# A change to a kernel

A Trainium2 kernel in raw Bass. Each change is traced through the code before it is run; then its result is given, and at the end why.

## The inputs

From the reference program:

~~~python
D_MODEL = 1024
BATCH = 1
SEQ = 1024
DEPTH = 1
DEC_BATCH = 8
DEC_SEQ = 1
PAST_LEN = 256
PAGE_SIZE = 128
SSM_INNER = 2 * D_MODEL
SSM_HEAD_DIM = 64
SSM_HEADS = SSM_INNER // SSM_HEAD_DIM
SSM_GROUPS = 4
SSM_STATE = 128
SSM_CONV = 4
SSM_CHUNK = 128
SSM_GN = SSM_GROUPS * SSM_STATE
SSM_CONV_DIM = SSM_INNER + 2 * SSM_GN
ATTN_HEAD_DIM = 64
ATTN_HEADS = D_MODEL // ATTN_HEAD_DIM
ATTN_KV_HEADS = 4
ATTN_WIDTH = ATTN_HEADS * ATTN_HEAD_DIM
IDX_HEADS = 4
IDX_DIM = 64
IDX_WEIGHT_SCALE = IDX_HEADS ** -0.5 * IDX_DIM ** -0.5
TOPK_MAX = 256
Q_BLOCK = 128
ROPE_THETA = 10000.0
FFN_HIDDEN = ((8 * D_MODEL + 3 * 256 - 1) // (3 * 256)) * 256
NORM_EPS = 1e-6
IN_SPLITS = (SSM_INNER, SSM_INNER, SSM_GN, SSM_GN, SSM_HEADS,
             ATTN_WIDTH, ATTN_KV_HEADS * ATTN_HEAD_DIM, ATTN_KV_HEADS * ATTN_HEAD_DIM,
             IDX_HEADS * IDX_DIM, IDX_DIM, IDX_HEADS, D_MODEL, D_MODEL)
IN_DIM = sum(IN_SPLITS)
kernel_name = 'ssd_dsa_gated_hybrid_step'
~~~

The reference program's inputs, by name, type and shape:

~~~text
x_prompt: float32 [1, 1024, 1024]
x_sample: float32 [8, 1, 1024]
cache_k: float32 [1, 20, 128, 4, 64]
cache_v: float32 [1, 20, 128, 4, 64]
cache_kidx: float32 [1, 20, 128, 64]
state_conv: float32 [1, 8, 3, 3072]
state_ssm: float32 [1, 8, 32, 64, 128]
page_table: int32 [8, 2]
c_prompt: float32 [1, 1024]
c_sample: float32 [8, 1024]
w_ada: float32 [1, 1024, 6144]
b_ada: float32 [1, 6144]
norm1_g: float32 [1, 1024]
w_in: float32 [1, 1024, 9060]
conv_w: float32 [1, 4, 3072]
conv_b: float32 [1, 3072]
dt_bias: float32 [1, 32]
a_log: float32 [1, 32]
d_skip: float32 [1, 32]
ssm_norm_g: float32 [1, 2048]
w_proj_ssm: float32 [1, 2048, 1024]
w_proj_attn: float32 [1, 1024, 1024]
w_out: float32 [1, 1024, 1024]
norm2_g: float32 [1, 1024]
w_ffn_in: float32 [1, 1024, 5632]
w_ffn_out: float32 [1, 2816, 1024]
final_g: float32 [1024]
~~~

## The kernel

This version passes the check below. Parts that the changes do not touch are left out, as marked.

~~~python
from contextlib import ExitStack
import concourse.bass as bass
from concourse import mybir
F32 = mybir.dt.float32
F32R = mybir.dt.float32r
I32 = mybir.dt.int32
BF16 = mybir.dt.bfloat16
ALU = mybir.AluOpType
ACT = mybir.ActivationFunctionType
AX = mybir.AxisListType
P = 128
D = 1024
SEQ, DEC = 1024, 8
NT = SEQ + DEC
TT = SEQ // P
KB = D // P
TC, CW = 3, NT // 3
EPS = 1e-6
INNER, HEADS, HD, GROUPS, NST, CONV = 2048, 32, 64, 4, 128, 4
# ... lines 20 to 25 left out
NPAGE = PAST // PAGE
SKEYS = PAST + 1
TOPK = min(256, SEQ // 4)
# ... lines 29 to 35 left out
FAR = -3.0e38
OFF = -1.0e30
# ... lines 38 to 44 left out
def weight_slabs(A):
# ... lines 46 to 48 left out
    def k8(at, n=256):
        return lambda s: s.rearrange("p (k n) -> p k n", k=KB)[:, :, at:at + n]
# ... lines 51 to 77 left out
def ring_load(K, eng, stage, used):
    first, last = K.span[stage]
    for n in range(first + RING, min(last + RING, len(K.slabs))):
        eng.wait_ge(*used(n - RING - first))
        for place, src in K.slabs[n]:
            eng.dma_start(place(K.ring[:, n % RING, :]), src).then_inc(K.landed[n % RING], 16)
def slab_of(K, n, k=KB):
    return K.ring[:, n % RING, :].rearrange("p (k n) -> p k n", k=k)
def modulation(K):
    nc, A, ps = K.nc, K.A, K.ps
    first, last = K.span["ada"]
    with ExitStack() as ctx:
        def sb(name, shape):
            return ctx.enter_context(nc.sbuf_tensor(name, shape, F32))
        c_rows = sb("c_rows", [9, D])
        c_silu = sb("c_silu", [9, D])
        cT = K.cT
        mod = sb("mod", [9, 2 * D])
        vec_rows = sb("vec_rows", [P, 2, P])
        c_in, vec_in, mod_b = K.sem("c_in"), K.sem("vec_in"), K.sem("mod_bias_in")
        silu_done, cT_ps, cT_done = K.sem("c_silu_done"), K.sem("cT_in_psum"), K.sem("cT_done")
# ... lines 99 to 105 stand in the diff
            sp.dma_start(c_rows[0:1, :], A["c_prompt"]).then_inc(c_in, 16)
            sp.dma_start(c_rows[1:9, :], A["c_sample"]).then_inc(c_in, 16)
            sp.dma_start(K.ident[:], A["k_ident"]).then_inc(K.ident_in, 16)
            for n in range(RING):
                for place, src in K.slabs[n]:
                    sp.dma_start(place(K.ring[:, n, :]), src).then_inc(K.landed[n], 16)
            sp.dma_start(mod[:, :], A["b_ada"][0, 0:2 * D].partition_broadcast(9)).then_inc(mod_b, 16)
            rows = ((0, 0, A["conv_w"][0].rearrange("i (b p) -> (i b) p", p=P), 96),
# ... lines 114 to 117 left out
            for part, r0, src, n in rows:
                sp.dma_start(vec_rows[r0:r0 + n, part, :], src).then_inc(vec_in, 16)
            for dst, name in ((K.le, "k_le"), (K.gt, "k_gt"), (K.ones, "k_ones"), (K.diag_off, "k_diag_off")):
# ... lines 121 to 130 left out
        def _(pe):
            pe.wait_ge(K.ident_in, 16)
            pe.wait_ge(silu_done, 1)
            for k in range(KB):
                mm = nc.tensor.transpose(ps[:, 7, 9 * k:9 * k + 9], c_silu[:, P * k:P * k + P], K.ident[0:9, 0:9])
            mm.then_inc(cT_ps, 1)
            pe.wait_ge(cT_done, 1)
            for n in range(first, last):
                i = n - first
                pe.wait_ge(*ring_landed(K, n))
# ... lines 141 to 147 stand in the diff
            nc.tensor.transpose(ps[:, 4, 0:120], vec_rows[0:120, 0, :], K.ident[0:120, 0:120])
            nc.tensor.transpose(ps[:, 4, 120:152], vec_rows[0:32, 1, :], K.ident[0:32, 0:32]).then_inc(vec_ps, 1)
            pe.wait_ge(summed, last - first)
            for a, part in enumerate((0, 1)):
                for k in range(KB):
                    mm = nc.tensor.transpose(ps[:, 5, (8 * a + k) * 9:(8 * a + k) * 9 + 9],
                                             mod[:, D * part + P * k:D * part + P * k + P], K.ident[0:9, 0:9])
            mm.then_inc(modT_ps, 1)
# ... lines 156 to 162 stand in the diff
                nc.vector.tensor_tensor(mod[:, 256 * i:256 * i + 256], ps[0:9, i % 2, 0:256],
                                        mod[:, 256 * i:256 * i + 256], ALU.add).then_inc(summed, 1)
            dve.wait_ge(vec_ps, 1)
            nc.vector.tensor_copy(K.vecs[:], ps[:, 4, 0:152]).then_inc(step, 1)
            dve.wait_ge(modT_ps, 1)
            nc.vector.tensor_copy(K.modT[:, 0:2].rearrange("p a k s -> p (a k s)"), ps[:, 5, 0:144]).then_inc(step, 1)
            dve.wait_ge(step, 2)
            sc = K.modT[:, 1, :, :]
            nc.vector.tensor_scalar(sc, sc, 1.0, None, ALU.add).then_inc(step, 1)
            dve.wait_ge(step, 3)
            g = K.vecs[:, 120:128].unsqueeze(2).to_broadcast([P, KB, 9])
            nc.vector.tensor_tensor(sc, sc, g, ALU.mult)
def norm_stage(K, tag, which, hT, source):
    nc, ps = K.nc, K.ps
    with ExitStack() as ctx:
        def sb(name, shape):
            return ctx.enter_context(nc.sbuf_tensor(tag + name, shape, F32))
        x = sb("x", [P, 3, D])
        xn = sb("xn", [P, 2, D])
        sq = sb("sq", [P, D])
# ... lines 183 to 187 left out
        block = ctx.enter_context(nc.Block())
# ... lines 189 to 196 left out
        def _(act):
            def square(t):
# ... lines 199 to 202 left out
                nc.scalar.activation(sq[0:r, :], x[0:r, t % 3, :], ACT.Square,
                                     accum_out=stat[0:r, 0, t:t + 1]).then_inc(squared, 1)
                act.wait_ge(mean, t + 1)
                nc.scalar.activation(stat[0:r, 2, t:t + 1], stat[0:r, 1, t:t + 1], ACT.Sqrt).then_inc(root, 1)
            def move(t):
                for h in range(2):
                    act.wait_ge(turned, 2 * t + h + 1)
                    for j in range(4):
                        k = 4 * h + j
                        mv = nc.scalar.activation(hT[:, k, P * t:P * t + P], ps[:, 2 * (t % 2) + h, P * j:P * j + P],
                                                  ACT.Identity, bias=K.modT[:, 2 * which, k, 0:1],
# ... lines 214 to 257 left out
def project(K, hT, T):
    nc, A, ps = K.nc, K.A, K.ps
# ... lines 260 to 262 left out
    with ExitStack() as ctx:
        def sb(name, shape):
            return ctx.enter_context(nc.sbuf_tensor(name, shape, F32))
# ... lines 266 to 312 left out
        def _(act):
            def rows(s):
                for t in range(9):
# ... lines 316 to 320 left out
                    nc.scalar.copy(dst, ps[0:r, (9 * s + t) % 4, 0:n]).then_inc(out_of_ps, 1)
# ... lines 322 to 381 left out
        def _(pe):
            def gemm_slab(s):
                n = first + s
                w = slab_of(K, n)
# ... lines 386 to 395 left out
            def turn_slab(s):
                for u in range(units_before[s], units_before[s + 1]):
# ... lines 398 to 400 left out
                    for j in range(4):
                        t = 4 * h + j
                        pe.wait_ge(rotated, roped_before[s] + t + 1)
                        mm = nc.tensor.transpose(ps[0:w, 4 + u % 3, P * j:P * j + P], src(t), K.ident[:])
                    mm.then_inc(turned, 1)
            gemm_slab(0)
            w = slab_of(K, first)
            for k in range(KB):
                mm = nc.tensor.matmul(ps[0:HEADS, 7, 0:DEC], w[:, k, 0:HEADS], hT[:, k, SEQ:NT],
# ... lines 410 to 415 left out
BIAS_AT = [P * i * (i + 1) // 2 for i in range(TT + 1)]
def select(K, hT, T):
    nc, A, ps = K.nc, K.A, K.ps
    first, last = K.span["gates"]
    with ExitStack() as ctx:
# ... lines 421 to 437 stand in the diff
        fill = []
# ... lines 439 to 445 stand in the diff
            order += [("index", IH * (i - 2) + h) for h in range(IH)]
# ... lines 447 to 452 stand in the diff
        @block.sync
        def _(sp):
            def used(i):
# ... lines 456 to 460 left out
        def _(pool):
            v, n = nc.gpsimd, [0]
            def link(ins):
                n[0] += 1
                ins.then_inc(score_step, 1)
# ... lines 466 to 474 stand in the diff
                    to = term[:, 0:L] if h else sc
                    v.tensor_tensor(to, relu[:, h, 0:L], w, ALU.mult).then_inc(relu_used, 1)
                    pool.wait_ge(relu_used, IH * (i - 2) + h + 1)
                    if h:
                        link(v.tensor_tensor(sc, sc, term[:, 0:L], ALU.add))
                v.tensor_tensor(sc[:, L - P:L], sc[:, L - P:L], K.diag_off[:], ALU.add).then_inc(score_done, 1)
        @block.tensor
        def _(pe):
            for kind, u in order:
                if kind == "index":
# ... lines 485 to 487 left out
                    rows = slice(HD * (h % 2), HD * (h % 2) + HD)
                    for c0 in range(0, P * (i + 1), 512):
                        n = min(512, P * (i + 1) - c0)
                        mm = nc.tensor.matmul(ps[:, 4 + 2 * (u % 2) + c0 // 512, 0:n],
                                              T.qiT[rows, h // 2, P * i:P * i + P], T.kiT[rows, c0:c0 + n],
                                              start=True, stop=True)
                    mm.then_inc(idx_ps, 1)
                else:
                    j = place[kind, u]
                    if j >= 4:
                        pe.wait_ge(*emptied(j - 4))
                    if kind == "mod":
# ... lines 500 to 507 stand in the diff
                        f, c = u // TC, u % TC
                        if u % (2 * TC) == 0:
                            pe.wait_ge(*ring_landed(K, first + 24 + f // 2))
                        w = slab_of(K, first + 24 + f // 2)
# ... lines 512 to 519 left out
                    w = slab_of(K, first + 3 * n)
# ... lines 521 to 525 left out
        def _(act):
            for kind, u in order:
                if kind == "index":
                    i, h = units[u]
                    L = P * (i + 1)
# ... lines 531 to 533 left out
                    nc.scalar.activation(relu[:, h, 0:L], ps[:, 4 + 2 * (u % 2):6 + 2 * (u % 2), :]
                                         .rearrange("p a n -> p (a n)")[:, 0:L], ACT.Relu).then_inc(relu_done, 1)
                elif kind == "xbc":
# ... lines 537 to 539 left out
                    nc.scalar.copy(xbc[:, u % 2, :], ps[:, place[kind, u] % 4, 0:CW]).then_inc(xbc_kept, 1)
                    act.wait_ge(xbc_kept, u + 1)
                    c = u % TC
                    act.dma_start(A["s_xbc"][u // TC, :, CW * c:CW * c + CW], xbc[:, u % 2, :]).then_inc(xbc_out[u % 2], 16)
                elif kind == "mod":
# ... lines 545 to 551 stand in the diff
                    n, fb, c = groups[u]
                    b = 2 * n + fb
                    act.wait_ge(gemm, u + 1)
                    if c == 0 and b >= 2:
                        act.wait_ge(sig_out[b % 2], 16 * (b // 2))
                    nc.scalar.activation(sig[:, b % 2, CW * c:CW * c + CW], ps[:, place[kind, u] % 4, 0:CW],
# ... lines 558 to 566 left out
        def _(dve):
            n = [0]
            def link(ins):
                n[0] += 1
                ins.then_inc(step, 1)
                dve.wait_ge(step, n[0])
            v = nc.vector
# ... lines 574 to 599 stand in the diff
        def sb(name, shape):
            return ctx.enter_context(nc.sbuf_tensor(name, shape, F32))
        prob = sb("prob", [P, 2, SEQ])
        probT = sb("probT", [P, 2, SEQ])
        y = sb("y", [P, 2, D])
        k_hi, k_lo = (ctx.enter_context(nc.sbuf_tensor(n, [P, KVH, SEQ], F32R)) for n in ("k_hi", "k_lo"))
        q_both = ctx.enter_context(nc.sbuf_tensor("q_both", [P, 2, AH // 2, P], F32R))
# ... lines 607 to 612 left out
        block = ctx.enter_context(nc.Block())
# ... lines 614 to 616 left out
        def chunks(i):
            L = P * (i + 1)
            if L <= 512:
                return 0, [(0, L)]
            at = P if L < 7 * P else 0
            return at, [(0, 512 - at), (512 - at, L)]
        @block.gpsimd
        def _(pool):
            half = AH // 2
            for i in range(TT):
                cols = slice(P * i, P * i + P)
# ... lines 628 to 633 left out
                for g in range(2):
# ... lines 635 to 639 left out
                    for odd in range(2):
                        own, other = slice(HD * odd, HD * odd + HD), slice(HD * (1 - odd), HD * (1 - odd) + HD)
# ... lines 642 to 644 left out
                        nc.gpsimd.tensor_copy(out[own, odd], q[own]).then_inc(q_rounded, 1)
                        pool.wait_ge(q_rounded, n + 1)
                        nc.gpsimd.tensor_tensor(out[other, odd], q[own], out[own, odd].bitcast(F32),
# ... lines 648 to 658 left out
        for e, (kind, q, _) in enumerate(events):
            seen[kind, q] = e
        def bank_free(eng, e):
            if e >= 3:
                kind, q, _ = events[e - 3]
                eng.wait_ge(t_moved if kind == "prob" else y_moved, q + 1)
        @block.tensor
        def _(pe):
            def qk_unit(n):
# ... lines 668 to 673 left out
                at, parts = chunks(i)
# ... lines 675 to 724 left out
        def _(dve):
            def logit(n):
                i = tile(n)
                L = P * (i + 1)
# ... lines 729 to 731 left out
                nc.vector.tensor_tensor_reduce(
                    out=prob[:, n % 2, 0:L], in0=ps[:, 2 * (n % 2):2 * (n % 2) + 2, :].rearrange("p a n -> p (a n)")[:, chunks(i)[0]:chunks(i)[0] + L],
                    in1=T.bias[:, BIAS_AT[i]:BIAS_AT[i] + L], scale=1.0, scalar=FAR, op0=ALU.add, op1=ALU.max,
                    accum_out=top[:, n % 2:n % 2 + 1]).then_inc(logits, 1)
# ... lines 736 to 754 left out
        def _(act):
            e = 0
            def move(upto):
                nonlocal e
                while e < upto:
                    kind, q, n = events[e]
                    if kind == "prob":
# ... lines 762 to 767 left out
                        nc.scalar.copy(probT[:, n % 2, P * b0:P * b0 + w], ps[:, 4 + e % 3, 0:w]).then_inc(t_moved, 1)
# ... lines 769 to 774 left out
            def exp(n):
                L = P * (tile(n) + 1)
# ... lines 777 to 779 left out
                nc.scalar.activation(prob[:, n % 2, 0:L], prob[:, n % 2, 0:L], ACT.Exp, bias=nbias[:, n % 2:n % 2 + 1],
                                     scale=ATT_SCALE, accum_out=total[:, n % 2:n % 2 + 1]).then_inc(probs, 1)
# ... lines 782 to 786 left out
def attend_samples(K, T):
    nc, A, ps = K.nc, K.A, K.ps
    KP = 2
    with ExitStack() as ctx:
        def sb(name, shape, dt=F32):
            return ctx.enter_context(nc.sbuf_tensor(name, shape, dt))
# ... lines 793 to 801 left out
        who, whoT = sb("who", [DEC, P]), sb("whoT", [P, DEC])
# ... lines 803 to 809 left out
        step = K.sem("sample_step")
# ... lines 811 to 818 left out
        def _(sp):
            sp.dma_start(pages[:], A["page_table"].rearrange("b j -> (b j)").unsqueeze(0)).then_inc(table_in, 16)
            sp.dma_start(who[:], A["k_who"]).then_inc(who_in, 16)
            sp.dma_start(A["s_att"].rearrange("k p n -> p k n")[:, :, 0:SEQ], T.qT[:, :, 0:SEQ]).then_inc(y_out, 16)
            sp.wait_ge(table_in, 16)
            for cache, dst, done in (("cache_kidx", ipage, i_in), ("cache_k", kpage, k_in), ("cache_v", vpage, v_in)):
                n_pool = A[cache].shape[1]
                for b in range(DEC):
                    for j in range(NPAGE):
                        at = sp.value_load(pages[0:1, NPAGE * b + j:NPAGE * b + j + 1], min_val=0, max_val=n_pool - 1)
# ... lines 829 to 832 left out
            sp.dma_start(A["s_att"].rearrange("k p n -> p k n")[:, :, SEQ:NT], T.qT[:, :, SEQ:NT]).then_inc(y_out, 16)
            sp.wait_ge(y_out, 32)
        @block.tensor
        def _(pe):
            tr, mm = nc.tensor.transpose, nc.tensor.matmul
            i8, i4 = K.ident[0:DEC, 0:DEC], K.ident[0:DEC, 0:DEC]
            pe.wait_ge(step, 1)
# ... lines 840 to 848 left out
            tr(ps[:, 0, 128:136], who[:], i8).then_inc(pe_small, 1)
# ... lines 850 to 899 left out
        def _(act):
# ... lines 901 to 914 left out
            nc.scalar.activation(sp_[:], sp_[:], ACT.Exp, bias=stat[:, 1:2], scale=ATT_SCALE,
                                 accum_out=stat[:, 2:3]).then_inc(exp_done, 1)
        @block.vector
        def _(dve):
            n = [0]
            v = nc.vector
            def link(ins):
                n[0] += 1
                ins.then_inc(step, 1)
                dve.wait_ge(step, n[0])
# ... lines 925 to 932 left out
            for p in range(KP):
                for g in range(2):
                    off = P * p + gq * (2 * p + g)
                    rows = slice(HD * g, HD * g + HD)
# ... lines 937 to 946 left out
            cur = ssc
            for r in range(STOPK // 8):
                link(v.max(s8[:], cur[:]))
                if r < STOPK // 8 - 1:
                    link(v.match_replace(swk[:], s8[:], cur[:], FAR))
                    cur = swk
            thr = s8[:, 7:8]
            link(v.tensor_scalar(swk[:], ssc[:], thr, None, ALU.is_gt, ALU.add, accum_out=scount[:, 0:1]))
            link(v.tensor_scalar(scount[:, 1:2], scount[:, 0:1], -1.0, float(STOPK), ALU.mult, ALU.add))
            link(v.tensor_scalar(seq_[:], ssc[:], thr, None, ALU.is_equal))
            link(v.tensor_tensor_scan(scu[:], K.ones[0:DEC, 0:1].to_broadcast([DEC, SKEYS]), seq_[:], 0.0, ALU.mult, ALU.add))
            link(v.scalar_tensor_tensor(scu[:], scu[:], scount[:, 1:2], seq_[:], ALU.is_le, ALU.mult))
            link(v.scalar_tensor_tensor(swk[:], swk[:], -1.0, scu[:], ALU.add, ALU.add))
            v.tensor_scalar(sbias[:], swk[:], -OFF, None, ALU.mult).then_inc(biased, 1)
# ... lines 961 to 967 left out
            v.tensor_scalar(sdiag[:], K.ident[:], sp_[:, PAST:SKEYS], None, ALU.mult).then_inc(diag_done, 1)
# ... lines 969 to 972 left out
            for p in range(KP):
                for g in range(2):
                    for odd in range(2):
                        kv = 2 * p + g
                        src = ps[HD * g:HD * g + HD, 6 + p, 0:P].rearrange("p (b k a o) -> p k a o b", k=KVH, a=2, o=2)
                        c = v.tensor_copy(T.qT[HD * odd:HD * odd + HD, 2 * kv:2 * kv + 2, SEQ:NT], src[:, kv, :, odd, :])
            c.then_inc(y_done, 1)
def steps(K, S):
    nc, A, ps = K.nc, K.A, K.ps
    NC = TT * HEADS
    W = NC + DEC
    with ExitStack() as ctx:
        def sb(name, shape):
            return ctx.enter_context(nc.sbuf_tensor(name, shape, F32))
        u, e, z, t, p = (sb("dt_" + n, [P, W]) for n in "uezts")
        a_row, a_col = sb("a_row", [P, HEADS]), sb("a_col", [HEADS, 1])
# ... lines 989 to 998 stand in the diff
        arg_ready, exp_done, a_done = K.sem("dt_arg"), K.sem("dt_exp"), K.sem("a_exp")
        dta_done, sums, decays = K.sem("dta_done"), K.sem("decay_sums"), K.sem("decays_done")
        sdec_arg, sdec, spread_ps = K.sem("sdecay_arg"), K.sem("sdecay_done"), K.sem("spread_in_psum")
        block = ctx.enter_context(nc.Block())
        @block.sync
        def _(sp):
            sp.dma_start(head_x[:], A["k_head"]).then_inc(head_in, 16)
            sp.dma_start(mod[:], A["s_mod"]).then_inc(mod_in, 16)
            sp.dma_start(mod_bias[:], A["b_ada"][0, 2 * D:6 * D].partition_broadcast(9)).then_inc(mod_in, 16)
# ... lines 1008 to 1013 left out
        def _(act):
# ... lines 1015 to 1021 left out
            for bank, dst in ((0, S.e_acs[:].rearrange("p c h -> p (c h)")), (1, d_end[:]),
                              (2, S.c_dec[:].rearrange("p c h -> p (c h)"))):
                nc.scalar.activation(dst, ps[:, bank, 0:NC], ACT.Exp).then_inc(decays, 1)
            for b in range(4):
                r, bank = P if b % 2 == 0 else DEC, 4 + 2 * (b % 2)
                act.wait_ge(gate_ps, b + 1)
                nc.scalar.copy(gate_sb[0:r, b, :], ps[0:r, bank:bank + 2, :].rearrange("p a n -> p (a n)")).then_inc(gate_done, 1)
        @block.gpsimd
        def _(pool):
# ... lines 1031 to 1050 stand in the diff
            gates(0)
            gates(1)
            pe.wait_ge(dta_done, 1)
# ... lines 1054 to 1056 left out
            nc.tensor.matmul(ps[:, 2, 0:NC], K.ones[:], dta, start=True, stop=True).then_inc(sums, 1)
# ... lines 1058 to 1064 left out
            pe.wait_ge(mod_done, 3)
# ... lines 1066 to 1069 left out
        def _(dve):
            n = [0]
            v = nc.vector
            def link(ins):
# ... lines 1074 to 1079 stand in the diff
            link(v.tensor_scalar(u[0:HEADS, NC:W], K.dtT_raw[:], K.heads_col[:, 0:1], None, ALU.add))
            v.scalar_tensor_tensor(e[:], u[:], -1.0, u[:], ALU.mult, ALU.min).then_inc(arg_ready, 1)
            dve.wait_ge(exp_done, 1)
# ... lines 1083 to 1096 left out
            v.tensor_tensor(S.dta[:], dt3, a_row[:].unsqueeze(1).to_broadcast([P, TT, HEADS]), ALU.mult).then_inc(dta_done, 1)
# ... lines 1098 to 1105 left out
            sc = K.modT[:, 3, :, :]
            v.tensor_scalar(sc, sc, 1.0, None, ALU.add).then_inc(modT_step, 1)
            dve.wait_ge(modT_step, 2)
            v.tensor_tensor(sc, sc, K.vecs[:, 128:136].unsqueeze(2).to_broadcast([P, KB, 9]), ALU.mult)
# ... lines 1110 to 1112 left out
def ssm(K, hT, S):
    nc, A, ps = K.nc, K.A, K.ps
# ... lines 1115 to 1117 left out
    with ExitStack() as ctx:
        def sb(name, shape):
            return ctx.enter_context(nc.sbuf_tensor(name, shape, F32))
        pre = sb("pre", [P, 2, PW])
        posts = sb("post", [P, 2, FBS, SEQ])
# ... lines 1123 to 1167 left out
        before = [sum(here[:c]) for c in range(TT + 1)]
# ... lines 1169 to 1177 left out
        def _(sp):
            def load_slab(g, i):
                n = slab(g, i) + RING
                if n < len(K.slabs):
                    sp.wait_ge(*((gemm, 18 * (g - 1) + 6 * (i + 1)) if i < 3 else (zs_ps, 2 * g + i - 2)))
                    for place, src in K.slabs[n]:
                        sp.dma_start(place(K.ring[:, n % RING, :]), src).then_inc(K.landed[n % RING], 16)
# ... lines 1185 to 1449 left out
        def _(act):
# ... lines 1451 to 1455 left out
            def keep(g, j):
# ... lines 1457 to 1461 left out
                a.copy(pre[:, f % 2, CONV - 1 + CW * c:CONV - 1 + CW * c + CW], ps[:, 6 + u % 2, 0:CW]).then_inc(pre_done, 1)
            def decay(g, c):
# ... lines 1464 to 1467 left out
                a.copy(xt[:], ps[:, 3, :]).then_inc(xt_done, 1)
# ... lines 1469 to 1491 left out
            def keep_final(g):
# ... lines 1493 to 1495 left out
                a.copy(fin[:].rearrange("p k n -> p (k n)"), ps[:, 4, :]).then_inc(fin_done, 1)
# ... lines 1497 to 1542 left out
        def _(dve):
            v = nc.vector
            nconv, nss, ny = [0], [0], [0]
            def link(ins, sem, count):
                count[0] += 1
                ins.then_inc(sem, 1)
                dve.wait_ge(sem, count[0])
            nconv[0] = 1
            def convolve(g, f):
# ... lines 1552 to 1560 left out
                v.tensor_copy(tail[:, f, :], src[:, SEQ:PW]).then_inc(tails, 1)
# ... lines 1562 to 1726 left out
class SplitRing:
# ... lines 1728 to 1736 left out
    def load(self, eng, n):
# ... lines 1738 to 1742 left out
        for at, src in parts:
            dst = self.raw[:, n % 2, :].rearrange("p (k n) -> p k n", n=256 if nk == KB else 512)
            w = src.shape[2]
            eng.dma_start(dst[:, 0:nk, at:at + w], src).then_inc(self.landed[n % 2], 16)
# ... lines 1747 to 1772 left out
        mm = nc.tensor.matmul(out, al, bh, start=False, stop=(i == len(terms) - 1))
    return mm
def merge(K, W, merged):
    nc, A, ps = K.nc, K.A, K.ps
# ... lines 1777 to 1779 left out
    with ExitStack() as ctx:
        def sb(name, shape, dt=F32):
            return ctx.enter_context(nc.sbuf_tensor(name, shape, dt))
# ... lines 1783 to 1785 left out
        part = sb("m_part", [P, 2, CW])
# ... lines 1787 to 1851 left out
        def _(dve):
# ... lines 1853 to 1860 left out
            for u in range(NU):
# ... lines 1862 to 1867 left out
                bank, to = ps[:, u % 8, 0:CW], merged[:, b, cols]
                dve.wait_ge(gemm, u + 1)
                if s == 0:
                    v.tensor_copy(to, bank).then_inc(freed, 1)
# ... lines 1872 to 1877 left out
                v.tensor_tensor(part[:, u % 2, :], bank, to if s == 1 else other, first_op).then_inc(freed, 1)
                dve.wait_ge(freed, u + 1)
                v.tensor_tensor(to, part[:, u % 2, :], other if s == 1 else to, second_op).then_inc(done, 1)
def project_out(K, W, merged, source):
    nc, A, ps = K.nc, K.A, K.ps
    first = W.span["out"][0]
    with ExitStack() as ctx:
        def sb(name, shape, dt=F32):
            return ctx.enter_context(nc.sbuf_tensor(name, shape, dt))
# ... lines 1887 to 1889 left out
        part = sb("o_part", [P, 2, 256])
# ... lines 1891 to 1908 left out
        def _(act):
            for t in range(9):
                nc.scalar.copy(hi[:, :, token_cols(t)], merged[:, :, token_cols(t)]).then_inc(hi_done, 1)
# ... lines 1912 to 1929 left out
        def _(dve):
# ... lines 1931 to 1939 left out
            for s in range(4):
                for t in range(9):
# ... lines 1942 to 1949 left out
                    v.tensor_tensor(x[0:r, t, cols], x[0:r, t, cols], part[0:r, u % 2, :], ALU.add).then_inc(added, 1)
def second_norm(K, W, x, hi, lo):
    nc, A, ps = K.nc, K.A, K.ps
    shift, scale = K.modT[:, 2, :, :], K.modT[:, 3, :, :]
    with ExitStack() as ctx:
        def sb(name, shape):
            return ctx.enter_context(nc.sbuf_tensor("n2" + name, shape, F32))
# ... lines 1957 to 1973 left out
        def _(act):
            def square(t):
# ... lines 1976 to 1979 left out
                nc.scalar.activation(sq[0:r, :], x[0:r, t, :], ACT.Square,
                                     accum_out=stat[0:r, 0, t:t + 1]).then_inc(squared, 1)
# ... lines 1982 to 1996 left out
        def _(dve):
            v = nc.vector
            def divide(t):
                r = rows_of(t)
                dve.wait_ge(squared, t + 1)
                v.tensor_scalar(stat[0:r, 1, t:t + 1], stat[0:r, 0, t:t + 1], 1.0 / D, EPS, ALU.mult, ALU.add).then_inc(mean, 1)
# ... lines 2003 to 2008 left out
            def part(t):
# ... lines 2010 to 2048 left out
def ffn(K, W, x, h_hi, h_lo):
    nc, A, ps = K.nc, K.A, K.ps
    first = W.span["ffn"][0]
    parts = ffn_parts()
    with ExitStack() as ctx:
        def sb(name, shape, dt=F32):
            return ctx.enter_context(nc.sbuf_tensor(name, shape, dt))
# ... lines 2056 to 2062 left out
        up, silu_done, act_done = K.sem("hidden_sums"), K.sem("silu_done"), K.sem("hidden_done")
# ... lines 2064 to 2088 left out
        def _(pe):
            n, i, d = first, 0, 0
            for f0, nf in parts:
                for f in range(nf):
                    pe.wait_ge(W.split, n + 1)
                    wh, wl = W.pair(n)
                    for c in range(TC):
# ... lines 2096 to 2102 left out
                        mm.then_inc(up, 1)
# ... lines 2104 to 2119 left out
        def _(act):
            for i in range(TC * FB):
                act.wait_ge(up, i + 1)
# ... lines 2123 to 2125 left out
            for t in range(9):
# ... lines 2127 to 2130 left out
                nc.scalar.activation(ps[0:r, 4:6, :].rearrange("p a n -> p (a n)"), x[0:r, t, :], ACT.Square,
                                     accum_out=stat[0:r, 0, t:t + 1]).then_inc(squared, 1)
# ... lines 2133 to 2135 left out
        def _(dve):
            v = nc.vector
            def final(t):
                r = rows_of(t)
                dve.wait_ge(squared, t + 1)
                v.tensor_scalar(stat[0:r, 1, t:t + 1], stat[0:r, 0, t:t + 1], 1.0 / D, EPS, ALU.mult, ALU.add).then_inc(mean, 1)
# ... lines 2142 to 2149 left out
            for f0, nf in parts:
                for f in range(nf):
                    for c in range(TC):
                        cols = slice(CW * c, CW * c + CW)
# ... lines 2154 to 2163 left out
                for h in range(2):
                    for t in range(9):
                        r, cols = rows_of(t), slice(512 * h, 512 * h + 512)
# ... lines 2167 to 2176 left out
def program(nc, A):
    K = Chip()
    K.nc, K.A = nc, A
    K.slabs, K.span = weight_slabs(A)
    A["s_sig"] = nc.dram_tensor("s_sig", (2 * KB, P, NT), F32, kind="Internal").ap()
    A["s_att"] = nc.dram_tensor("s_att", (KB, P, NT), F32, kind="Internal").ap()
# ... lines 2183 to 2189 stand in the diff
            return (into or ctx).enter_context(nc.sbuf_tensor(name, shape, F32))
        K.lent = []
        kept = lambda name: ctx.enter_context(nc.semaphore(name))
# ... lines 2193 to 2204 left out
        K.sem = lend
# ... lines 2206 to 2210 left out
        K.store_sem = stores.__getitem__
        K.ps = ctx.enter_context(nc.psum_tensor("ps", [P, 8, 512], F32))
        K.landed = [kept(f"slab_landed{i}") for i in range(RING)]
        K.ident_in, K.const_in = kept("ident_in"), kept("const_in")
# ... lines 2215 to 2221 stand in the diff
            return xp[P * t:P * t + P, :] if t < TT else xs
        with ExitStack() as first:
            K.ring = sb("ring", [P, RING, SLAB], first)
            K.le, K.gt, K.ones, K.diag_off = (sb(n, [P, P], first) for n in ("le", "gt", "ones", "diag_off"))
# ... lines 2226 to 2230 left out
            with ExitStack() as att:
                T = Chip()
# ... lines 2233 to 2235 left out
                T.q_s, T.k_s = sb("q_s", [DEC, D], att), sb("k_s", [DEC, KVH * HD], att)
                T.qi_s, T.ki_s = sb("qi_s", [DEC, IH * HD], att), sb("ki_s", [DEC, HD], att)
                T.dt_raw, T.dtT_raw = K.dt_raw, K.dtT_raw
                with ExitStack() as keys:
                    T.kT = sb("kT", [P, KVH, SEQ], keys)
                    T.bias = keys.enter_context(nc.sbuf_tensor("sel_bias", [P, BIAS_AT[TT]], BF16))
                    with ExitStack() as index:
                        T.kiT, T.qiT = sb("kiT", [P, SEQ], index), sb("qiT", [P, 2, SEQ], index)
# ... lines 2244 to 2258 left out
        with ExitStack() as second:
            W = SplitRing(K, second, lambda name: second.enter_context(nc.semaphore(name)))
# ... lines 2261 to 2264 left out
            with ExitStack() as mlp:
                x1 = sb("x1", [P, 9, D], mlp)
                h_hi, h_lo = (mlp.enter_context(nc.sbuf_tensor(n, [P, KB, NT], F32R)) for n in ("h_hi", "h_lo"))
# ... lines 2268 to 2305 left out
    arrays, A = {}, {}
# ... lines 2307 to 2310 left out
        A[name] = nc.dram_tensor(f"in_{name}", a.shape, _mybir.dt.from_np(a.dtype), kind="ExternalInput").ap()
    for name, shape in _OUTS:
        A[name] = nc.dram_tensor(f"out_{name}", shape, F32, kind="ExternalOutput").ap()
# ... lines 2314 to 2316 left out
~~~

## The check

Each version is built for the chip and then run in the instruction-level simulator with its race detector on. The run must end, and the outputs must be finite and agree with the reference within bounds. A version can fail by a data race, a semaphore race, a deadlock, NaN or inf, wrong values, a read of memory that it has not written, or a refusal by the build. The simulator fills memory that was never written with NaN and refuses most reads of bytes that still belong to an earlier tile.

## Change 1, to the kernel above

~~~diff
--- before.py
+++ after.py
@@ -99,7 +99,7 @@
         vec_ps = K.sem("vec_in_psum")
         prod, summed = K.sem("mod_product"), K.sem("mod_summed")
         modT_ps, modT_done = K.sem("modT_in_psum"), K.sem("modT_done")
-        step = K.sem("mod_vector_step")
+        step, cT_clear = K.sem("mod_vector_step"), K.sem("cT_cleared")
         block = ctx.enter_context(nc.Block())
         @block.sync
         def _(sp):
@@ -141,7 +141,7 @@
                 if i >= 2:
                     pe.wait_ge(summed, i - 1)
                 for k in range(KB):
-                    mm = nc.tensor.matmul(ps[0:9, i % 2, 0:256], cT[:, k, :], slab_of(K, n)[:, k, :],
+                    mm = nc.tensor.matmul(ps[0:9, i % 2, 0:256], cT[:, k, 0:9], slab_of(K, n)[:, k, :],
                                           start=(k == 0), stop=(k == KB - 1))
                 mm.then_inc(prod, 1)
             pe.wait_ge(vec_in, 80)
@@ -156,7 +156,9 @@
         @block.vector
         def _(dve):
             dve.wait_ge(cT_ps, 1)
-            nc.vector.tensor_copy(cT[:].rearrange("p k s -> p (k s)"), ps[:, 7, 0:72]).then_inc(cT_done, 1)
+            nc.vector.memset(cT[:], 0.0).then_inc(cT_clear, 1)
+            dve.wait_ge(cT_clear, 1)
+            nc.vector.tensor_copy(cT[:, :, 0:9], ps[:, 7, 0:72].rearrange("p (k s) -> p k s", k=KB)).then_inc(cT_done, 1)
             dve.wait_ge(mod_b, 16)
             for i in range(last - first):
                 dve.wait_ge(prod, i + 1)
@@ -421,17 +423,19 @@
         def sb(name, shape):
             return ctx.enter_context(nc.sbuf_tensor(name, shape, F32))
         relu = sb("relu", [P, IH, SEQ])
-        score, term = sb("score", [P, 2, SEQ]), sb("score_term", [P, SEQ])
-        work, eq, cum = (sb(n, [P, SEQ]) for n in ("work", "eq", "cum"))
-        top8, count = sb("top8", [P, 2, 8]), sb("count", [P, 2])
+        score, term = sb("score", [P, BIAS_AT[TT] - BIAS_AT[2]]), sb("score_term", [P, SEQ])
+        above, equal = (ctx.enter_context(nc.sbuf_tensor(n, [P, SEQ], BF16)) for n in ("above", "equal"))
+        cum = sb("cum", [P, SEQ])
+        thr, drop = (ctx.enter_context(nc.sbuf_tensor(n, [P, TT], I32)) for n in ("threshold_bits", "dropped_bit"))
+        count, room = sb("count", [P, TT]), sb("room", [P, TT])
         sig = sb("sig", [P, 2, NT])
         xbc = sb("xbc_out", [P, 2, CW])
         xbc_sum, xbc_kept, xbc_out = K.sem("xbc0_sums"), K.sem("xbc0_kept"), [K.sem(f"xbc0_stored{i}") for i in range(2)]
-        mod_new = sb("mod_new", [9, 2, 256])
+        mod_new = sb("mod_new", [P, 2, 256])
         gemm, sig_done, sig_out = K.sem("gate_sums"), K.sem("gate_sigmoids"), [K.store_sem(f"gate_out{i}") for i in range(2)]
         idx_ps, relu_done, relu_used = K.sem("index_in_psum"), K.sem("index_relus"), K.sem("index_relus_used")
         step = K.sem("select_step")
-        score_step, score_done, picked = K.sem("score_step"), K.sem("score_done"), K.sem("keys_picked")
+        score_step, score_done = K.sem("score_step"), K.sem("score_done")
         mod_sum, mod_kept, mod_out = K.sem("mod_sums"), K.sem("mod_kept"), [K.store_sem(f"mod_stored{i}") for i in range(2)]
         block = ctx.enter_context(nc.Block())
         groups = [(n, fb, c) for n in range(8) for fb in range(2) for c in range(TC)]
@@ -439,7 +443,7 @@
         for n in range(8):
             fill += [("gate", 6 * n + j) for j in range(6)] + [("mod", 2 * n + j) for j in range(2)]
         fill += [("xbc", j) for j in range(6 * TC)]
-        take = dict(zip(range(2, TT), (6, 9, 10, 12, 14, 31)))
+        take = dict(zip(range(2, TT), (2, 2, 3, 3, 4, 68)))
         units = [(i, h) for i in range(2, TT) for h in range(IH)]
         order, g = [], 0
         for i in range(2, TT):
@@ -447,6 +451,9 @@
             order += fill[g:g + take[i]]
             g += take[i]
         place = {f: j for j, f in enumerate(fill)}
+        def score_of(i):
+            at = BIAS_AT[i] - BIAS_AT[2]
+            return score[:, at:at + P * (i + 1)]
         def emptied(j):
             kind, u = fill[j]
             return {"gate": sig_done, "mod": mod_kept, "xbc": xbc_kept}[kind], u + 1
@@ -466,9 +473,7 @@
                 pool.wait_ge(score_step, n[0])
             for i in range(2, TT):
                 L = P * (i + 1)
-                sc = score[:, i % 2, 0:L]
-                if i >= 4:
-                    pool.wait_ge(picked, i - 3)
+                sc = score_of(i)
                 for h in range(IH):
                     pool.wait_ge(relu_done, IH * (i - 2) + h + 1)
                     w = T.wi[:, i, h:h + 1].to_broadcast([P, L])
@@ -500,8 +505,9 @@
                         n = first + 3 * (u // 2) + 1 + u % 2
                         pe.wait_ge(*ring_landed(K, n))
                         for k in range(KB):
-                            mm = nc.tensor.matmul(ps[0:9, j % 4, 0:256], K.cT[:, k, :], slab_of(K, n)[:, k, :],
-                                                  start=(k == 0), stop=(k == KB - 1))
+                            r = 32 * (k % 4)
+                            mm = nc.tensor.matmul(ps[r:r + 32, j % 4, 0:256], K.cT[:, k, :], slab_of(K, n)[:, k, :],
+                                                  start=(k < 4), stop=(k >= 4))
                         mm.then_inc(mod_sum, 1)
                         continue
                     if kind == "xbc":
@@ -545,7 +551,7 @@
                     act.wait_ge(mod_sum, u + 1)
                     if u >= 2:
                         act.wait_ge(mod_out[u % 2], 16 * (u // 2))
-                    nc.scalar.copy(mod_new[:, u % 2, :], ps[0:9, place[kind, u] % 4, 0:256]).then_inc(mod_kept, 1)
+                    nc.scalar.copy(mod_new[:, u % 2, :], ps[:, place[kind, u] % 4, 0:256]).then_inc(mod_kept, 1)
                     act.wait_ge(mod_kept, u + 1)
                     act.dma_start(A["s_mod"][:, 256 * u:256 * u + 256], mod_new[:, u % 2, :]).then_inc(mod_out[u % 2], 16)
                 else:
@@ -574,26 +580,38 @@
             link(v.tensor_copy(T.bias[:, 0:P], K.diag_off[:]))
             link(v.memset(T.bias[:, P:2 * P], 0.0))
             link(v.tensor_copy(T.bias[:, 2 * P:3 * P], K.diag_off[:]))
-            for i in range(2, TT):
-                L = P * (i + 1)
-                sc, wk, e, cu = score[:, i % 2, 0:L], work[:, 0:L], eq[:, 0:L], cum[:, 0:L]
-                dve.wait_ge(score_done, i - 1)
-                cur = sc
-                for r in range(TOPK // 8):
-                    m8 = top8[:, r % 2, :]
-                    link(v.max(m8, cur))
-                    if r < TOPK // 8 - 1:
-                        link(v.match_replace(wk, m8, cur, FAR))
-                        cur = wk
-                thr = m8[:, 7:8]
-                link(v.tensor_scalar(wk, sc, thr, None, ALU.is_gt, ALU.add, accum_out=count[:, 0:1]))
-                link(v.tensor_scalar(count[:, 1:2], count[:, 0:1], -1.0, float(TOPK), ALU.mult, ALU.add))
-                v.tensor_scalar(e, sc, thr, None, ALU.is_equal).then_inc(picked, 1)
-                dve.wait_ge(picked, i - 1)
-                link(v.tensor_tensor_scan(cu, K.ones[:, 0:1].to_broadcast([P, L]), e, 0.0, ALU.mult, ALU.add))
-                link(v.scalar_tensor_tensor(cu, cu, count[:, 1:2], e, ALU.is_le, ALU.mult))
-                link(v.scalar_tensor_tensor(wk, wk, -1.0, cu, ALU.add, ALU.add))
-                link(v.tensor_scalar(T.bias[:, BIAS_AT[i]:BIAS_AT[i] + L], wk, -OFF, None, ALU.mult))
+            thr_f = thr[:].bitcast(F32)
+            def tally(blocks):
+                for i in blocks:
+                    a = v.tensor_scalar(above[:, 0:P * (i + 1)], score_of(i), thr_f[:, i:i + 1], None, ALU.is_ge, ALU.add,
+                                        accum_out=count[:, i:i + 1])
+                link(a)
+            for blocks in ((2, 3, 4), (5, 6, 7)):
+                own = slice(blocks[0], blocks[-1] + 1)
+                link(v.memset(thr_f[:, own], 0.0))
+                dve.wait_ge(score_done, blocks[-1] - 1)
+                tally(blocks)
+                link(v.tensor_scalar(thr[:, own], count[:, own], TOPK - 0.5, -1.0, ALU.is_lt, ALU.mult))
+                link(v.tensor_scalar(thr[:, own], thr[:, own], 1 << 30, None, ALU.bitwise_xor))
+                for b in range(30, -1, -1):
+                    tally(blocks)
+                    link(v.tensor_scalar(drop[:, own], count[:, own], TOPK - 0.5, float(1 << b), ALU.is_lt, ALU.mult))
+                    if b:
+                        link(v.scalar_tensor_tensor(thr[:, own], drop[:, own], 1 << (b - 1), thr[:, own],
+                                                    ALU.bitwise_xor, ALU.bitwise_xor))
+                    else:
+                        link(v.tensor_tensor(thr[:, own], thr[:, own], drop[:, own], ALU.bitwise_xor))
+                for i in blocks:
+                    L = P * (i + 1)
+                    sc, t = score_of(i), thr_f[:, i:i + 1]
+                    up, e, cu = above[:, 0:L], equal[:, 0:L], cum[:, 0:L]
+                    link(v.tensor_scalar(up, sc, t, None, ALU.is_gt, ALU.add, accum_out=count[:, i:i + 1]))
+                    link(v.tensor_scalar(room[:, i:i + 1], count[:, i:i + 1], -1.0, float(TOPK), ALU.mult, ALU.add))
+                    link(v.tensor_scalar(e, sc, t, None, ALU.is_equal))
+                    link(v.tensor_tensor_scan(cu, K.ones[:, 0:1].to_broadcast([P, L]), e, 0.0, ALU.mult, ALU.add))
+                    link(v.scalar_tensor_tensor(cu, cu, room[:, i:i + 1], e, ALU.is_le, ALU.mult))
+                    link(v.scalar_tensor_tensor(cu, up, -1.0, cu, ALU.add, ALU.add))
+                    link(v.tensor_scalar(T.bias[:, BIAS_AT[i]:BIAS_AT[i] + L], cu, -OFF, None, ALU.mult))
 def attend(K, T):
     nc, ps = K.nc, K.ps
     with ExitStack() as ctx:
@@ -989,10 +1007,11 @@
         head_x = sb("head_x", [HEADS, INNER])
         spread = sb("spread", [HEADS, 17])
         d_end = sb("d_end", [P, NC])
-        mod = sb("mod3", [9, 4 * D])
+        mod = sb("mod3", [P, 4 * D])
+        who = sb("mod_who", [P, 9])
         mod_bias = sb("mod_bias", [9, 4 * D])
         gate_sb = sb("gate_sb", [P, 4, D])
-        mod_done = K.sem("mod_done")
+        mod_done, who_done = K.sem("mod_done"), K.sem("mod_who_done")
         mod_in, modT_ps, modT_step = K.sem("mod3_in"), K.sem("modT_in_psum"), K.sem("modT_step")
         gate_ps, gate_done, gate_out = K.sem("gate_in_psum"), K.sem("gate_done"), K.sem("gate_stored")
         head_in, step = K.sem("head_in"), K.sem("dt_step")
@@ -1031,20 +1050,21 @@
             pool.wait_ge(mod_in, 32)
             for c0, n in ((D, 2 * D), (0, D), (3 * D, D)):
                 cols = slice(c0, c0 + n)
-                nc.gpsimd.tensor_tensor(mod[:, cols], mod[:, cols], mod_bias[:, cols], ALU.add).then_inc(mod_done, 1)
+                nc.gpsimd.tensor_tensor(mod[0:9, cols], mod[0:9, cols], mod_bias[:, cols], ALU.add).then_inc(mod_done, 1)
         @block.tensor
         def _(pe):
             pe.wait_ge(mod_done, 1)
+            pe.wait_ge(who_done, 4)
             for a, part in enumerate((1, 2)):
                 for k in range(KB):
-                    mm = nc.tensor.transpose(ps[:, 3, 272 + (8 * a + k) * 9:272 + (8 * a + k) * 9 + 9],
-                                             mod[:, D * part + P * k:D * part + P * k + P], K.ident[0:9, 0:9])
+                    mm = nc.tensor.matmul(ps[:, 3, 272 + (8 * a + k) * 9:272 + (8 * a + k) * 9 + 9],
+                                          mod[:, D * part + P * k:D * part + P * k + P], who[:], start=True, stop=True)
             mm.then_inc(modT_ps, 1)
             def gates(b):
                 base, r, bank = (0 if b < 2 else 3 * D), (P if b % 2 == 0 else DEC), 4 + 2 * (b % 2)
-                who = K.ident[0:9, 0:1].to_broadcast([9, P]) if b % 2 == 0 else K.ident[0:9, 1:9]
+                rows = who[:, 0:1].to_broadcast([P, P]) if b % 2 == 0 else who[:, 1:9]
                 for h in range(2):
-                    mm = nc.tensor.matmul(ps[0:r, bank + h, :], who, mod[:, base + 512 * h:base + 512 * h + 512],
+                    mm = nc.tensor.matmul(ps[0:r, bank + h, :], rows, mod[:, base + 512 * h:base + 512 * h + 512],
                                           start=True, stop=True)
                 mm.then_inc(gate_ps, 1)
             pe.wait_ge(mod_done, 2)
@@ -1074,6 +1094,10 @@
                 n[0] += 1
                 ins.then_inc(step, 1)
                 dve.wait_ge(step, n[0])
+            v.tensor_copy(who[:], K.ident[:, 0:9]).then_inc(who_done, 1)
+            for q in range(1, 4):
+                dve.wait_ge(who_done, q)
+                v.tensor_tensor(who[:], who[:], K.ident[:, 32 * q:32 * q + 9], ALU.add).then_inc(who_done, 1)
             link(v.memset(u[:, NC:W], 0.0))
             link(v.tensor_tensor(u[:, 0:NC].rearrange("p (c h) -> p c h", h=HEADS), K.dt_raw[:],
                                  K.heads_row[:, 0, :].unsqueeze(1).to_broadcast([P, TT, HEADS]), ALU.add))
@@ -2183,7 +2207,7 @@
     A["s_ssm"] = nc.dram_tensor("s_ssm", (2 * KB, P, SEQ), F32, kind="Internal").ap()
     A["s_x1"] = nc.dram_tensor("s_x1", (NT, D), F32, kind="Internal").ap()
     A["s_xbc"] = nc.dram_tensor("s_xbc", (6, P, NT), F32, kind="Internal").ap()
-    A["s_mod"] = nc.dram_tensor("s_mod", (9, 4 * D), F32, kind="Internal").ap()
+    A["s_mod"] = nc.dram_tensor("s_mod", (P, 4 * D), F32, kind="Internal").ap()
     A["s_gates"] = nc.dram_tensor("s_gates", (4, P, D), F32, kind="Internal").ap()
     with ExitStack() as ctx:
         def sb(name, shape, into=None):
@@ -2215,7 +2239,7 @@
         K.ident = sb("ident", [P, P])
         K.vecs = sb("vecs", [P, 152])
         K.modT = sb("modT", [P, 4, KB, 9])
-        K.cT = sb("cT", [P, KB, 9])
+        K.cT = sb("cT", [P, KB, 32])
         K.ysT = sb("ysT", [P, INNER // P, DEC])
         xp, xs = A["x_prompt"][0], A["x_sample"][:, 0]
         def x_tile(t):
~~~

### Trace

**Step 1. Hunks in order.**
- `modulation`: new semaphore `cT_clear`. The matmul stationary becomes `cT[:, k, 0:9]`. A memset of `cT` precedes the copy out of bank 7.
- `score` becomes 4224 words; `above` and `equal` are BF16; `thr` and `drop` are I32 `[P, 8]`; `count` is widened to `[P, TT]` and `room` is added. `mod_new` has 128 partitions, and `picked` is gone.
- `take` is (2, 2, 3, 3, 4, 68). `score_of` is new.
- Pool loses its wait on `picked`.
- The mod matmul writes quadrant `32 * (k % 4)` of bank `j % 4`. ACT copies and stores 128 rows.
- The DVE top-k becomes a bit search over blocks (2,3,4), then (5,6,7).
- `steps`: `mod` is `[P, 4D]`, and `who` `[P, 9]` comes with `who_done`. The transposes become matmuls against `who`, and the gates use `who`.
- `program`: `s_mod` is `(P, 4D)` and `cT` is `[P, KB, 32]`.

**Step 2. cT.** Are columns 9 to 31 written before use? `memset(cT[:], 0.0)` increments `cT_clear`, `dve.wait_ge(cT_clear, 1)` follows, and then the copy fills `[:, :, 0:9]` from 72 columns viewed as 8 by 9. `cT_done` reaches 1 only after the copy, and PE waits for it. The ada matmul then has 9 stationary columns and a 9-partition output. The sizes agree.

**Step 3. Order and ring.** The old takes sum to 6+9+10+12+14+31 = 82, and the new ones to 2+2+3+3+4+68 = 82. `fill` holds 8·8 + 18 = 82 entries. PE and ACT walk the same `order`, and fill entries keep their sequence, so `place`, the banks and slab consumption are unchanged. The SP `used` lines are left out.

**Step 4. Removed wait.** `picked` kept Pool from overwriting `score[:, i % 2]`. Now i=2 has words 0..383, i=3 has 384..895 and i=7 has 3200..4223. These regions are disjoint, so nothing is overwritten. Pool no longer depends on DVE, so the removal cannot create a cycle. Relu reuse is still counted by `relu_used`, and `term` is protected by `link`.

**Step 5. Mod partial sums.** k=0..3 start quadrants 0, 32, 64 and 96; k=4..7 add to the same four. Does the start at k=1 clear quadrant 0's bits? The Trainium skill's PSUM page says that `first_mm` clears the bank only over the quadrants written, so k=4 still adds to k=0's result. Each output is exactly 32 partitions at an aligned start, with 32 stationary columns and 256 fp32 of output. All writes use the full 128 rows, so no two row tiles share the bank. `mm.then_inc(mod_sum, 1)` is on the last matmul, and matmuls complete in order. ACT then reads 128 partitions, all written. Rows 9..31 of each quadrant are zero by step 2.

**Step 6. Store and reload.** `mod_new[:, u % 2, :]` goes to `s_mod[:, 256u:256u+256]` for u=0..15, covering 4096 columns and 128 rows. `mod_out` still counts 16 per store. The load into `mod[:]` has matching shapes. Bias goes to rows 0:9 only, so it enters the sum once.

**Step 7. who.** The copy gives `who_done` 1. q=1 waits for 1 and gives 2, q=2 gives 3, q=3 gives 4. The last slice is ident columns 96..104. `who[p, s]` is 1 for p = 32q+s. PE waits for 4 before its first read. `mod[:, 128 columns]`ᵀ times `who` gives `[128, 9]`, the sum of the four partials. Columns 272..415 fit bank 3. Gates give `[128, 512]` or `[8, 512]` from 128 contraction rows. Waits on `mod_done` 1, 2 and 3 cover D..3D, 0..D and 3D..4D. Pool's `mod_in` wait also orders rows 9..127.

**Step 8. Tally without waits.** Three `tensor_scalar` instructions write overlapping parts of `above`, and only the last is linked. Does this race? Nothing reads `above` during the search; it is a discarded output. The counts occupy separate columns, but the earlier two are read after only the last one's increment. The VectorE queue is strict FIFO, and `c.then_inc(y_done, 1)` likewise lets one increment cover several copies. The Trainium skill warns about same-engine read-after-write; here the read follows a wait. It does not say outright how overlapping writes by neighbouring VectorE instructions are judged. This remains a small risk. The final `up` is linked before its reader.

**Step 9. Bit search, nonnegative side.** With thr 0.0 and count ≥ 256, the first result is 0, and XOR gives 0x40000000. At b=30, too few keys give drop 2^30. The combined XOR removes bit 30 and sets bit 29. A middle trip, b=15, does the same with bit 14. b=0 only removes. The result is the largest pattern whose count reaches 256, which is the 256th largest score.

**Step 10. Negative side.** Count below 256 gives -1, or 0xFFFFFFFF; XOR gives 0xBFFFFFFF. Too few keys restores the bit, so the magnitude grows; enough keys leaves it cleared. Does a NaN threshold get compared? Restoring bit 30 gives the next trial 0xDFFFFFFF, about -3.7e19. Row p of block i has 128i+p+1 ≥ 257 unmasked keys, so that trial is accepted and the exponent never becomes all ones. The positive side would need scores near 2^127.

**Step 11. Operand forms.** Powers of two up to 2^30 are exact in fp32 and fit int32. The Trainium skill says bit-mode immediates are raw 32-bit patterns; the code gives integers there and floats for arithmetic. The builder's encoding is not printed. The pointer scalar is an F32 view. `above` is BF16 but holds only 0 or 1, and `accum_out` is F32, so counts up to 1024 are exact. `cum` stays F32 in the scan.

**Step 12. Waits and tail.** `score_done` reaches 3 after i=4 and 6 after i=7, matching `blocks[-1] - 1`. With the exact 256th value, `up`, `room`, `e` and `cu` compute the old formula: (above − 1) + admitted ties, times 1e30. `thr_f` is memset and linked before its first read, so no unwritten word is used.

**Step 13. Space.** `score` adds 8704 bytes, the work, eq and BF16 exchange saves 4096, small columns add 56, and `cT` adds 736: about 5400 per partition. RING and several buffers are left out, so the total cannot be formed.

**Step 14. Weighing.** No printed line yields a certain fault. The riskiest new access is the unlinked overlapping write of `above`, closed by FIFO order and `link(a)` before the counts are read. Residual risks are the space total, the immediate encoding and a builder check on BF16 output beside an accumulator. The forecast is a pass.

Verdict before the run: it passes the check (chance of passing: 77 in 100).

### Result

The version failed with a data race.

~~~text
RaceCondition: Single-core race (core 0)
WRITE(above) without proper synchronization with prior op WRITE(above) which is DVE instruction #311, but this WRITE is only synchronized with DVE instructions through #310.
Prior Instruction I-3605 : DVE TensorScalarPtr wait:S[score_done]>=3 out=[dt.bfloat16@above_set:[[1024, 128], [1, 384]], dt.float32@count_set+2:[[8, 128], [1, 1]]] in=[dt.float32@score_set:[[4224, 128], [1, 384]], dt.float32@threshold_bits_set+2:[[8, 128], [1, 1]]] op0=AluOpType.is_ge reverse0=False op1=AluOpType.add reverse1=False apply_transpose=False is_tensor_scalar_addr=False is_scalar_tensor_tensor=False is_tensor_tensor_scan=False negate_second_output=False 
Current Instruction I-3606 : DVE TensorScalarPtr out=[dt.bfloat16@above_set:[[1024, 128], [1, 512]], dt.float32@count_set+3:[[8, 128], [1, 1]]] in=[dt.float32@score_set+384:[[4224, 128], [1, 512]], dt.float32@threshold_bits_set+3:[[8, 128], [1, 1]]] op0=AluOpType.is_ge reverse0=False op1=AluOpType.add reverse1=False apply_transpose=False is_tensor_scalar_addr=False is_scalar_tensor_tensor=False is_tensor_tensor_scan=False negate_second_output=False 
~~~

## Trying a fix

The message reports a write-after-write. Prior I-3605 is the tally of block 2: BF16 `above` columns 0 to 383, count column 2. Current I-3606 is block 3: `above` columns 0 to 511, count column 3. I-3605 is DVE instruction #311, while I-3606 is synchronized only through #310. In `tally`, only the last instruction reaches `link(a)`, so the three outputs start at column 0 with no wait between them. Step 8 noticed this, but queue order does not establish completion. A repair needs waits, explicit drains or separate outputs. `T.bias` already has disjoint BF16 slices: `BIAS_AT[i]` to `BIAS_AT[i] + P * (i + 1)`. Using those keeps one wait per tally and adds no buffer. The second triple goes through the same line; the other printed uses of `above` are linked.

~~~diff
--- before.py
+++ after.py
@@ -584,5 +584,5 @@
             def tally(blocks):
                 for i in blocks:
-                    a = v.tensor_scalar(above[:, 0:P * (i + 1)], score_of(i), thr_f[:, i:i + 1], None, ALU.is_ge, ALU.add,
+                    a = v.tensor_scalar(T.bias[:, BIAS_AT[i]:BIAS_AT[i + 1]], score_of(i), thr_f[:, i:i + 1], None, ALU.is_ge, ALU.add,
                                         accum_out=count[:, i:i + 1])
                 link(a)
~~~

`BIAS_AT[i + 1] - BIAS_AT[i]` is `P * (i + 1)`, so widths match and the three outputs no longer overlap. `link(a)` separates successive tallies and precedes the final bias writes, which replace every scratch value before `select` ends. Columns 0 to 383 stay untouched, and no space is added. The run now enters the bit search for the first time, so integer immediates, conversion to I32 or the quadrant sums could still show a hidden fault. A pass is likelier than not. Chance of passing: 82 in 100.

The patched version passed the check.

The run confirms that disjoint slices of `T.bias` remove the reported overlap, and that the rest of change 1 passes with it; the patched version was not run on a chip. The patch cures the fault with no added wait or buffer and keeps one wait per group tally. It gives up only independence: the search now borrows `T.bias` as scratch before the final values replace it. No other printed place needs mending. Some lines of `select` are left out; that none of them reads or writes these slices of `T.bias` during the search rests on the run, not on the print.

## Why change 1 failed

The rule comes from the message: two overlapping VectorE writes need a wait or an explicit drain between them, and program order does not count. Before the change, each write to `work` went through `link`, and `eq` was followed by its wait on `picked`.

The code indicates that only the checker objects: nothing reads what a tally writes to `above`, the readers of `above` follow its linked `is_gt` write, and the counts have separate columns. A chip was not run.

The trace in hindsight. Step 8 found the exact pair and then dismissed it. It treated a strict FIFO queue as ordering overlapping writes, and a discarded output as exempt. FIFO gives issue order, and a write-write check does not ask whether anyone reads the bytes.

Its precedent does not fit: the copies before `c.then_inc(y_done, 1)` go to disjoint parts of `T.qT`, selected by `HD * odd` and `2 * kv`. The new final loop, by contrast, links each reuse of `above`.

Step 8 was right that one increment after the group serves the three counts; the patched version keeps that form. Step 14 repeated the error by saying that FIFO order and `link(a)` close the overlap, although `link(a)` comes after all three writes. The 5400 bytes of step 13 recount correctly, and the patched version adds nothing to them.

To carry over. When a loop drops per-instruction waits and keeps one after its last instruction, compare the output ranges of all its instructions, throwaway outputs beside an accumulator included. Under this checker, overlapping VectorE writes need a wait or an explicit drain between them, or disjoint destinations.
